# A change to a kernel

A Trainium2 kernel in raw Bass. Each change is traced through the code before it is run; then its result is given, and at the end why.

## The inputs

From the reference program:

~~~python
D_MODEL = 1024
BATCH = 1
SEQ = 256
DEPTH = 2
BLOCK = 128
HEAD_DIM = 64
N_HEADS_FOX = 16
N_HEADS_DIL = 16
WIDTH_FOX = N_HEADS_FOX * HEAD_DIM
WIDTH_DIL = N_HEADS_DIL * HEAD_DIM
DIL_PATTERNS = ((128, 1), (512, 4), (2048, 16))
N_HEADS_RET = 4
RET_QK_DIM = 256
RET_V_DIM = 512
RET_CHUNK = 128
ROT_BASE = 10000.0
EPS = 1e-6
NEG = -1e30
N_EVEN = (DEPTH + 1) // 2
N_ODD = DEPTH // 2
EVEN_IN = 4 * WIDTH_FOX + N_HEADS_FOX + 4 * WIDTH_DIL
EVEN_MIX = WIDTH_FOX + WIDTH_DIL
ODD_IN = 2 * N_HEADS_RET * RET_QK_DIM + 2 * N_HEADS_RET * RET_V_DIM
ODD_MIX = N_HEADS_RET * RET_V_DIM
f32 = jnp.float32
N_HEADS = 8
N_KV = 2
HPG = N_HEADS // N_KV
ATTN_W = N_HEADS * HEAD_DIM
KV_W = N_KV * HEAD_DIM
CONV_CH = D_MODEL - ATTN_W
CONV_W = 3
D_MIX = ATTN_W + CONV_CH
CMP_BLOCK = 32
CMP_STRIDE = 16
CMP_HIDDEN = 256
SEL_BLOCK = 64
SEL_TOPN = 16
WINDOW = 512
WIN_QBLOCK = 128
SEL_QCHUNK = 64
D_FF = 2816
N_EXPERTS = 8
TOP_K = 2
D_FF_EXPERT = 1408
N_DENSE = (DEPTH + 1) // 2
def setup_inputs(seed=0):
    out = dict(first_inputs(seed))
    for name, value in second_inputs(seed + 1).items():
        if name != "x":
            out[name + "_2"] = value
    return out
def setup_inputs(seed=0):
    import zlib
    import numpy as np
    out = dict(_drawn_inputs(seed))
    spreads = {}
    factors = {'even_norm': 4.29, 'cmp_pos_2': 4.638, 'cmp_b1_2': 8.0, 'cmp_b2_2': 8.0, 'odd_norm': 8.0}
    for name, (base, spread) in spreads.items():
        noise = np.random.default_rng([zlib.crc32(name.encode()), seed]).standard_normal(out[name].shape)
        drawn = base * np.exp(spread * noise) if base else spread * noise
        out[name] = jnp.asarray(drawn.astype(out[name].dtype))
    for name, factor in factors.items():
        out[name] = (out[name] * factor).astype(out[name].dtype)
    return out
~~~

## The kernel

This version passes the check below. Parts that the changes do not touch are left out, as marked.

~~~python
from contextlib import ExitStack
import numpy as np
import concourse.bass as bass
from concourse import mybir
P = 128
S = 256
NT = S // P
D = 1024
KD = D // P
SLOT = 2048
RING, RING_BEFORE = 3, 4
HD = 64
AHEAD = 3
HF = 16
RH, RQK, RV = 4, 256, 512
NH, NKV = 8, 2
NCMP = 15
CB, CS = 32, 16
DEPTH = 2
FT = 22
# ... lines 21 to 24 left out
SCALE = HD ** -0.5
ALPHA = (2 * DEPTH) ** 0.25
EPS, LN_EPS = 1e-6, 1e-5
# ... lines 28 to 31 left out
AX = mybir.AxisListType
EV_V, EV_G = (0, 20), (24, 28)
EV_OUT = 32
OD_V, OD_QK, OD_G, OD_OUT = 40, 48, 56, 64
L_IN = (72, 124)
I_KC, I_Q, I_KS, I_U, I_W1, I_C, I_B = 2, (1, 4), 3, (5, 7), (6, 8, 10, 11), (9, 12), (13, 14)
# ... lines 38 to 43 stand in the diff
PLACES_BEFORE = 2
PLACE = [s % PLACES_BEFORE for s in range(MOE)] + PAIR_PLACES * (PAIRS + 1)
def ring_of(s):
    return RING_BEFORE if s < MOE else RING
L_BANK = {I_U[0]: 2, I_U[1]: 1, I_C[0]: 2, I_C[1]: 1, I_B[0]: 2, I_B[1]: 1, **{m: 0 for m in I_W1}}
def bank_of(s):
    for a0 in L_IN:
        if s - a0 in L_BANK:
            return (a0 + L_BANK[s - a0]) % 3
    return s % 3
# ... lines 54 to 126 left out
class Ticks:
    def __init__(self, eng, sem):
        self.eng, self.sem, self.n = eng, sem, 0
    def __call__(self, ins):
        ins.then_inc(self.sem, 1)
        self.n += 1
    def sync(self):
        self.eng.wait_ge(self.sem, self.n)
def build(nc, a, out):
    ctx = ExitStack()
    with ctx:
        def sb(name, shape, dt=F32):
            return ctx.enter_context(nc.sbuf_tensor(name, shape, dt))
        def sem(name):
            return ctx.enter_context(nc.semaphore(name))
        raw = [sb(f"raw{j}", [P, SLOT]) for j in range(RING_BEFORE)]
        raw_end = nc.sbuf_base
        w_hi = [sb(f"w_hi{j}", [P, SLOT], F32R) for j in range(RING)]
# ... lines 145 to 151 stand in the diff
        x = sb("x", [P, NT, D])
        const = sb("const", [P, N_CONST])
        vec = sb("vec", [P, N_VEC])
        small = sb("small", [P, KD, 3, 2, 24], F32R)
        small_hi, small_lo = (small[:, :, :, j, :] for j in range(2))
        arena_at = nc.sbuf_base
        arena = sb("arena", [P, 8192])
        raw.append(nc.alloc_sbuf_tensor_at("raw_in_arena", [P, SLOT], F32, offset=arena_at + 4 * 4096))
        prob_at = nc.sbuf_base
        prob = sb("prob", [P, 2 * AHEAD, 384])
        o_room = sb("o_room", [P, 512])
        probT = sb("probT", [P, 2, 384])
        stat = sb("stat", [P, 2 * AHEAD, 6])
        tiny = sb("tiny", [P, 256])
        part_at = nc.sbuf_base
        part = sb("part", [P, 2, 512])
        fox_rows = nc.alloc_sbuf_tensor_at("fox_rows", [P, S], F32R, offset=part_at)
        fox_pick = sb("fox_pick", [P, HF], F32R)
        extra = sb("extra", [P, N_EXTRA])
# ... lines 171 to 178 left out
        end_rows = y_spare[1][:, :, :].rearrange("p a b -> p (a b)")[:, FT * P:FT * P + 2 * D]
# ... lines 180 to 214 left out
        g_ps = [ctx.enter_context(nc.psum_tensor(f"g_ps{j}", [P, 512], F32)) for j in range(3)]
        a_ps = [ctx.enter_context(nc.psum_tensor(f"a_ps{j}", [P, 512], F32)) for j in range(4)]
# ... lines 217 to 222 left out
        def rounded(name, at, shape):
            return nc.alloc_sbuf_tensor_at(name, [P, *shape], F32R, offset=at)
# ... lines 225 to 228 left out
        t_hi, t_lo = (u.rearrange("p a b -> p (a b)")[:, FT * P:FT * P + NT * D].rearrange("p (a b) -> p a b", a=NT)
                      for u in (y_hi[:, :, :], y_lo[:, :, :]))
        ym_hi, ym_lo = (u.rearrange("p a b -> p (a b)")[:, 0:FT * P].rearrange("p (a b) -> p a b", a=FT)
                        for u in (y_hi[:, :, :], y_lo[:, :, :]))
        gate_of = extra[:, 448:450]
        row_of = sb("row_of", [P, 2], mybir.dt.int32)
# ... lines 235 to 242 left out
        loops = sb("loops", [1, 2], mybir.dt.int32)
# ... lines 244 to 246 left out
        def gate_view(s):
            flat = prob[:, :, :].rearrange("p a b -> p (a b)")
            return flat[:, (s % 3) * 512:(s % 3 + 1) * 512]
# ... lines 250 to 252 left out
        def gate_of_unit(u):
            return gate_view(u)[:, 0:S].rearrange("p (m c) -> p m c", m=2)
        def unit_half(u, which):
            return g_ps[u % 3][:, :].rearrange("p (m g c) -> p m g c", m=2, g=2)[:, :, which, :]
        ident = const[:, C_ID:C_ID + P]
        raw_in = [sem(f"raw_in{j}") for j in range(PLACES)]
        hi_done, lo_done = sem("hi_done"), sem("lo_done")
        used = sem("used")
        g_free = [sem(f"g_free{j}") for j in range(3)]
        ident_in, const_in, vec_in, small_in = sem("ident_in"), sem("const_in"), sem("vec_in"), sem("small_in")
        x_in = [sem("x_in0"), sem("x_in1")]
        extra_in, rows_in, w2_in = sem("extra_in"), sem("rows_in"), sem("w2_in")
        odd_gain_in = sem("odd_gain_in")
        small_hi_done, small_done = sem("small_hi_done"), sem("small_done")
        act_own, dve_own, pool_own = sem("act_own"), sem("dve_own"), sem("pool_own")
        root_in, root_done = sem("root_in"), sem("root_done")
# ... lines 269 to 275 stand in the diff
        tr_done, pv_done, o_free = (sem(n) for n in ("tr_done", "pv_done", "o_free"))
        pt_done = [sem("pt_even"), sem("pt_odd")]
        gate_done, y_made, y_split = sem("gate_done"), sem("y_made"), sem("y_split")
        y_last_hi = sem("y_last_hi")
        r_sc, r_dec, r_out, r_norm, r_tr, r_hi, r_lo = (
            sem("r_" + n) for n in ("sc", "dec", "out", "norm", "tr", "hi", "lo"))
# ... lines 282 to 302 left out
        g_nth = {s: sum(1 for r in g_slots if r < s and bank_of(r) == bank_of(s)) for s in g_slots}
# ... lines 304 to 311 left out
        def pairs_even(b):
            q_, k_, v_ = qkv[b]
            at_k, at_v = (8, 0) if b == 0 else (16, EV_V[1])
            def copied(s):
                return (g_free[bank_of(s)], g_nth[s] + 1)
            return [dict(q=[q_[b0:b0 + 64, p, :] for b0 in (0, 64)], k=[k_[b0:b0 + 64, p, :] for b0 in (0, 64)],
                         v=[[v_[t][:, HD * h:HD * h + HD] for t in range(NT)] for h in (2 * p, 2 * p + 1)],
                         mask="dil" if b else "causal", fox=None if b else 2 * p, gate=None, group=p,
                         first=True, last=True, k_ready=copied(at_k + p // 2),
# ... lines 321 to 366 left out
        def _(sp):
            def load(s, to, turn=0):
                if LAST_THERE[to] is not None:
                    sp.wait_ge(lo_done, LAST_THERE[to] + 1 + turn)
# ... lines 371 to 407 left out
        def _(pool):
# ... lines 409 to 423 left out
            def split_y(made, count, src, at, n, turn=0):
# ... lines 425 to 427 left out
                pool.wait_ge(pool_own, own.n + FT * turn)
# ... lines 429 to 438 left out
            def load_rows(i):
                pool.dma_start(gain_of(i), a["rows"][i - 2, 0]).then_inc(rows_in, 16)
                for b in range(2):
                    pool.dma_start(bias_of(i, b), a["rows"][i - 2, 1][:, 512 * b:512 * b + 512]).then_inc(rows_in, 16)
            def load_both_rows(i):
                pool.dma_start(view(5120 if i == 2 else 4096, (2, D)),
                               a["rows"][i - 2].rearrange("a p d -> p a d")).then_inc(rows_in, 16)
# ... lines 446 to 466 left out
            for l in range(DEPTH):
# ... lines 468 to 489 left out
                else:
# ... lines 491 to 508 left out
                    pool.dma_start(end_rows.rearrange("p (a d) -> p a d", a=2),
                                   a["rows"][4].rearrange("a p d -> p a d")).then_inc(rows_in, 16)
# ... lines 511 to 517 left out
        def _(pe):
# ... lines 519 to 529 left out
            def keep_busy(n, j, free):
                pe.wait_ge(g_free[j], free)
# ... lines 532 to 536 left out
            def weights(s, shape):
                kw = dict(zip("kc", shape))
                return pick((w_hi[w_place(s)], w_lo[w_place(s)]), lambda t: t[:, :].rearrange("p (k c) -> p k c", **kw))
            def rows_slot(s, amid=None):
                pe.wait_ge(lo_done, s + 1)
                if g_nth[s] > 0:
                    pe.wait_ge(g_free[bank_of(s)], g_nth[s])
                w = weights(s, (KD, S))
                for m in range(2):
                    if m and amid:
                        amid()
                    for k in range(KD):
                        mm = parts_mm(g_ps[bank_of(s)][:, m * S:(m + 1) * S],
                                      pick(w, lambda t: t[:, k, m * P:(m + 1) * P]),
                                      pick(from_x, lambda t: t[:, k, :]), k == 0, k == KD - 1)
                mm.then_inc(used, 1)
# ... lines 553 to 562 left out
            def out_slot(s, order, n, rows_ready=None):
                pe.wait_ge(lo_done, s + n + 1)
# ... lines 565 to 567 left out
            def out_tail(i, s, order, first, second, ready):
                end = len(order) - 1
                for t, slots in enumerate((first, second)):
                    for n in slots:
                        pe.wait_ge(lo_done, s + n + 1)
# ... lines 573 to 580 left out
            def turn_rows_of(i, t, b):
                rows = z if i < 2 else x
# ... lines 583 to 596 left out
            def wide_free(s, t):
                if g_nth[s + t] > 0:
                    pe.wait_ge(g_free[bank_of(s + t)], g_nth[s + t])
            def wide_slot(s, half):
                pe.wait_ge(lo_done, s + half + 1)
# ... lines 602 to 606 left out
            def wide_part(i, s, half):
                def part_of(t, ks):
                    if t == 0 and ks[0] == 0:
                        pe.wait_ge(lo_done, s + half + 1)
# ... lines 611 to 618 left out
            def token_part(i, s):
                def part_of(t, ks):
                    if t == 0 and ks[0] == 0:
                        pe.wait_ge(lo_done, s + 1)
                        if g_nth[s] > 0:
                            pe.wait_ge(g_free[bank_of(s)], g_nth[s])
# ... lines 625 to 669 left out
            def attention(jobs, a0, outs_read, between, l_of=None):
                def scores(i, jb):
# ... lines 672 to 676 left out
                    if jb["mask"] == "cmp":
                        for t in range(NT):
                            for p in range(NH // 2):
                                at, g = (4 * t + p) * NCMP, p // 2
                                for h in range(2):
                                    rows = slice(64 * h, 64 * h + 64)
# ... lines 683 to 711 left out
                def values(i, jb):
# ... lines 713 to 718 left out
                    if jb["mask"] == "cmp":
                        two = cmp_banks(l_of)
                        for bank, count in two:
                            pe.wait_ge(g_free[bank], count)
# ... lines 723 to 745 left out
            def plain_half(s, half):
                w = weights(s, (KD, S))
                if s < 2:
                    pe.wait_ge((half_lo, lo_done)[half], s + 1)
                elif half == 0:
                    pe.wait_ge(lo_done, s + 1)
                if half == 0 and g_nth[s] > 0:
                    pe.wait_ge(g_free[bank_of(s)], g_nth[s])
# ... lines 754 to 821 left out
            for s in range(OD_QK, OD_QK + 8):
                rows_slot(s)
            wide_slot(OD_G, 0)
            pe.wait_ge(r_qk, 8)
            for h in range(RH):
# ... lines 827 to 838 left out
                sT, hv = prob[:, 4 + h % 2, :], slice(h * RV, (h + 1) * RV)
# ... lines 840 to 857 left out
                if n == 3:
                    pe.wait_ge(r_ev, 8)
                pe.wait_ge(r_lo, 2 * OUT_ODD[n][0] + 2)
                out_slot(OD_OUT, OUT_ODD, n)
                if n < 2:
                    turn_outputs(6 + n)
# ... lines 864 to 873 stand in the diff
                            for t in range(NT):
                                tr = turned(o_ps[:, j * S + t * P:j * S + (t + 1) * P], part[:, j, t * P:(t + 1) * P])
                        tr.then_inc(ff_tr, 1)
                def down(c, t, n):
                    w = weights(s0 + FT + c, (2, D))
                    for k in range(2):
                        mm = parts_mm(out_bank(t, n)[:, :],
                                      pick(from_y, lambda u: u[:, 2 * c + k, t * P:(t + 1) * P]),
                                      pick(w, lambda u: u[:, k, n * 512:(n + 1) * 512]), c == 0 and k == 0,
                                      c == FT // 2 - 1 and k == 1)
                    return mm
                tiles = [(t, n) for t in range(NT) for n in range(2)]
                tail = range(FT // 2 - FFN_TAIL, FT // 2)
                for c in range(FT // 2 - FFN_TAIL):
                    pe.wait_ge(lo_done, s0 + FT + c + 1)
                    pe.wait_ge(y_split, Y_FFN + 2 * c + 2)
                    for t, n in tiles:
                        mm = down(c, t, n)
                    mm.then_inc(used, 1)
                pe.wait_ge(y_split, Y_FFN + FT)
                for n in range(2):
                    for c in tail:
                        pe.wait_ge(lo_done, s0 + FT + c + 1)
# ... lines 897 to 908 left out
            for l in range(DEPTH):
                s0 = L_IN[l]
                token_parts = [token_part(2 + 2 * l, s0 + m) for m in (0, I_Q[0])]
# ... lines 912 to 915 left out
                rows_slot(s0 + I_KC)
                pe.wait_ge(q_copied, l + 1)
                for m in range(2):
                    for t in range(NT):
                        at = m * S + t * P
                        tr = turned(g_ps[bank_of(s0 + I_Q[0])][:, at:at + P], q_rows[:, t, m * P:(m + 1) * P])
                tr.then_inc(q_turned, 1)
                fold_rows(1 + l)
                for s in (s0 + I_KS, s0 + I_Q[1]):
                    rows_slot(s)
                def compress(kind, h):
                    s, j = s0 + I_W1[2 * kind + h], kv_turn(l)[0]
                    if kind == 0 and h == 0:
                        pe.wait_ge(xc_split, l + 1)
                        pe.wait_ge(g_free[j], kv_turn(l)[1])
                    pe.wait_ge(lo_done, s + 1)
                    wh, wl = weights(s, (KD, S))
                    for k in range(KD):
                        out_, row = slice(kind * S, (kind + 1) * S), 16 * kind + KD * h + k
                        pe.matmul(g_ps[j][0:60, out_], xs[:, row, :, :].rearrange("p b c -> p (b c)"), wh[:, k, :],
                                  start=kind == 0 and h == 0 and k == 0, stop=False, skip_group_check=True)
# ... lines 937 to 956 left out
                def between(i):
# ... lines 958 to 964 left out
                    if i == STEP_OUT[0]:
                        pe.wait_ge(mx_done, 2 * (A_L[l] + 9))
                        pe.wait_ge(lo_done, L_WO[l] + 1)
# ... lines 968 to 970 left out
                    if i == STEP_OUT[1]:
                        for h in range(2):
                            pe.wait_ge(pt_done[h], A_L[l] + 9)
                        pe.wait_ge(lo_done, L_WO[l] + 2)
# ... lines 975 to 1026 left out
            def gate_up(i, earlier):
                pe.wait_ge(m_xlo, (4 if earlier else 2) + 4 * i)
                for u in range(UNITS):
                    bank = g_ps[u % 3]
# ... lines 1031 to 1034 left out
                    for half in range(2):
                        s = MOE + 2 * u + half
                        pe.wait_ge(lo_done, s + 1 + 33 * i)
# ... lines 1038 to 1062 left out
            def down(i, last):
# ... lines 1064 to 1068 left out
                for c in range(UNITS - 2 if last else UNITS):
                    s = MOE + FT + c
                    pe.wait_ge(lo_done, s + 1 + 33 * i)
# ... lines 1072 to 1099 left out
                for n in range(2):
                    for c in (UNITS - 2, UNITS - 1):
                        pe.wait_ge(lo_done, MOE + FT + c + 1 + 33 * i)
# ... lines 1103 to 1121 left out
        def _(act):
# ... lines 1123 to 1131 left out
            def ahead(s, turn=0):
                if s < MOE - RING_BEFORE:
                    split_hi(s + RING_BEFORE, turn, s + RING_BEFORE)
                elif s >= MOE - RING:
                    split_hi(s + RING, turn, s + RING + 33 * turn)
            def copy_slot(s, dst):
                act.wait_ge(used, s + 1)
                src = g_ps[bank_of(s)][:, :].rearrange("p (a b) -> p a b", a=2)
                act.activation(dst, src, ACT.Copy).then_inc(g_free[bank_of(s)], 1)
# ... lines 1141 to 1146 left out
            def attention(jobs, a0, between, group_copy=None):
                def exps(i, h):
# ... lines 1149 to 1155 left out
                    for t, (at, keys) in enumerate(spans(jobs[i])):
                        pr = prob[:, slot, at:at + keys]
                        ins = act.activation(pr, pr, ACT.Exp, bias=stat[:, slot, t:t + 1], scale=-1.0,
                                             accum_out=stat[:, slot, 2 + t:3 + t])
                    ins.then_inc(ex_done, 1)
# ... lines 1161 to 1184 left out
            def even_slot(s, prepare=True):
# ... lines 1186 to 1188 left out
                if s >= EV_G[0]:
                    ins = act.activation(gate_even(s - EV_G[0]), g_ps[bank_of(s)][:, :], ACT.Silu)
                elif b and m >= 8:
                    if s % 2:
                        for t in range(NT):
                            r = s - 1 + t
                            ins = act.activation(qkv[1][2][t][:, (m - 8) // 2 * 512:(m - 8) // 2 * 512 + 512],
                                                 g_ps[bank_of(r)][:, :], ACT.Copy)
                            ins.then_inc(g_free[bank_of(r)], 1)
                    ahead(s)
                    return
                elif s - EV_V[b] in range(4):
                    for t in range(NT):
                        ins = act.activation(qkv[b][2][t][:, m % 4 * S:(m % 4 + 1) * S], src[:, t, :], ACT.Copy,
                                             scale=tiny[:, 228 + t:229 + t] if s < 4 else 1.0)
                else:
                    which = m // 4 - (1 if b == 0 else 0)
                    ins = act.activation(qkv[b][which][:, 2 * (m % 4):2 * (m % 4) + 2, :], src, ACT.Copy)
                ins.then_inc(g_free[bank_of(s)], 1)
# ... lines 1208 to 1227 left out
            for b in range(2):
                act.wait_ge(zT_made, 4 * b + 4)
                act.activation(x_hi[:, 4 * b:4 * b + 4, :], xT[:, 4 * b:4 * b + 4, :], ACT.Copy).then_inc(n_hi, 2)
# ... lines 1231 to 1250 left out
            for b in (0, 64):
                ins = act.activation(fox_rows[b:b + HF, :], a_ps[1][0:HF, 0:S], ACT.Copy, scale=-1.0 / SCALE)
            ins.then_inc(f_hi, 1)
# ... lines 1254 to 1267 left out
            for m in range(8):
                if m % 2:
                    act.wait_ge(used, OD_V + m + 1)
                    for t in range(NT):
                        j = bank_of(OD_V + m - 1 + t)
                        act.activation(rv[:, t, (m - 1) * S:(m + 1) * S], g_ps[j][:, :], ACT.Copy).then_inc(g_free[j], 1)
# ... lines 1274 to 1277 left out
            def gate_slot(u):
                act.wait_ge(used, OD_G + u + 1)
                for e in ((u - 1, u) if u % 2 else ()):
# ... lines 1281 to 1283 left out
                    act.activation(gate_view(s), g_ps[bank_of(s)][:, :], ACT.Silu).then_inc(g_free[bank_of(s)], 1)
# ... lines 1285 to 1316 left out
            for l in range(DEPTH):
                s0 = L_IN[l]
                j = bank_of(s0)
                act.wait_ge(used, s0 + 1)
                act.activation(sv[:, :, :, :].rearrange("p t b d -> p t (b d)"), g_ps[j][:, :].rearrange("p (a b) -> p a b", a=2),
                               ACT.Copy).then_inc(g_free[j], 1)
                j = bank_of(s0 + I_Q[0])
                act.wait_ge(used, s0 + I_Q[0] + 1)
                act.activation(q_rows, g_ps[j][:, :].rearrange("p (a b) -> p a b", a=2), ACT.Copy).then_inc(q_copied, 1)
# ... lines 1326 to 1330 left out
                act.activation(sq[:, 0:2, :], g_ps[j][:, :].rearrange("p (a b) -> p a b", a=2), ACT.Copy).then_inc(g_free[j], 1)
# ... lines 1332 to 1338 left out
                for g in range(NKV):
                    for d in range(2):
                        ins = act.activation(skd[64 * d:64 * d + 64, :, g, :],
                                             g_ps[bank_of(s)][64 * g:64 * g + 64, :].rearrange("p (a b) -> p a b", a=2),
                                             ACT.Copy)
                ins.then_inc(g_free[bank_of(s)], 1)
# ... lines 1345 to 1347 left out
                def gelus():
                    act.wait_ge(hid_turned, l + 1)
                    act.wait_ge(z_pad, 2 + l)
                    for kind in range(2):
                        for m in range(2):
                            b1 = V_B1 + 4 * l + 2 * kind + m
                            c = 2 * kind + m
                            src = g_ps[kv_turn(l)[0]][:, c * 64:c * 64 + 30]
                            if kind == 0:
                                act.activation(hid[:, 0, m, :], src, ACT.Gelu_apprx_tanh, bias=vec[:, b1:b1 + 1])
                            else:
                                src = src.rearrange("p (g c) -> p g c", g=2)
                                for g in range(NKV):
                                    ins = act.activation(hid_v[:, m, g, :, 0:NCMP],
                                                         src[:, g, :].unsqueeze(1).to_broadcast([P, 4, NCMP]),
                                                         ACT.Gelu_apprx_tanh, bias=vec[:, b1:b1 + 1])
                    ins.then_inc(hid_done, 1)
                def between(i):
                    if i == STEP_GELU:
                        gelus()
                    for m in L_STEPS.get(i, ()):
                        if m in I_U:
                            k = 2 * I_U.index(m)
                            copy_slot(s0 + m, cu[:, k:k + 2, :])
                            continue
                        if m == I_B[1]:
                            for j in range(2):
                                s = s0 + I_B[j]
                                act.wait_ge(g_free[bank_of(s)], g_nth[s] + 1)
                                act.activation(y_hi[:, 4 + 2 * j:6 + 2 * j, :],
                                               part[:, j, :].rearrange("p (a b) -> p a b", a=2), ACT.Copy).then_inc(c_hi, 1)
                        if m == I_W1[-1]:
                            act.wait_ge(used, s0 + m + 1)
                            act.activation(hid_rows, g_ps[kv_turn(l)[0]][0:60, :], ACT.Copy).then_inc(hid_copied, 1)
                        ahead(s0 + m)
# ... lines 1383 to 1393 left out
                    if not (l and t):
                        ahead(L_WO[l] + 2 + t)
                    if l:
                        act.wait_ge(n_h, 4 * i + 2 * t + 2)
                        act.activation(t_hi[:, t, :], x[:, t, :], ACT.Copy).then_inc(m_thi, 1)
                if l:
# ... lines 1400 to 1405 stand in the diff
                                       g_ps[bank_of(s)][:, :].rearrange("p (t g c) -> p t g c", t=2, g=2)[:, :, 0, :],
                                       ACT.Silu).then_inc(gate_done, 1)
                    else:
                        act.activation(gate_view(s)[:, 0:S], g_ps[bank_of(s)][:, 0:S], ACT.Silu).then_inc(gate_done, 1)
                if l == 0:
                    for m in range(2):
                        hidden(m)
# ... lines 1413 to 1424 stand in the diff
                    ahead(FFN_DOWN + 9)
                    hi_x(4, 1)
                    ahead(FFN_DOWN + 10)
                else:
                    def next_x(q, count, bank=o_ps):
                        act.wait_ge(m_x, count)
                        act.activation(x_hi[:, 2 * q:2 * q + 2, :], bank[:, :].rearrange("p (a b) -> p a b", a=2),
# ... lines 1432 to 1440 left out
                    def gate_up(i):
                        for u in range(UNITS):
# ... lines 1443 to 1447 left out
                            act.activation(gate_of_unit(u), unit_half(u, 0), ACT.Silu).then_inc(m_silu, 1)
                            ahead(s + 1, i)
                    def down(i, last):
                        for c in range(UNITS):
                            if c < 2:
                                y_high(UNITS - 2 + c, i)
                            if last and c == 4:
                                act.wait_ge(m_turn_sel, 1)
                                act.activation(back[:, :, :], o_ps[:, :].rearrange("p (a b) -> p a b", a=2), ACT.Copy)
                            if c == 6:
                                high_out(0, i, last)
                            if not (last and c >= 8):
                                ahead(MOE + FT + c, i)
                            if c in GATHER and not last:
                                q = GATHER.index(c)
                                next_x(q, 5 + q + 4 * i)
                        high_out(1, i, last)
                    def high_out(e, i, last=False):
                        ends_alone = last and e == 1
                        if not ends_alone:
                            act.wait_ge(used, MOE + FT + (6 if e == 0 else 11) + 33 * i)
                        act.wait_ge(m_back, 1 + i)
                        for n in range(2):
                            if ends_alone and n == 0:
                                act.wait_ge(m_first, 1)
                            elif ends_alone:
                                act.wait_ge(used, MOE + FT + 11 + 33 * i)
# ... lines 1475 to 1488 left out
        def _(dve):
            own = Ticks(dve, dve_own)
            def split_lo(s, turn, slot):
# ... lines 1492 to 1496 left out
                dve.tensor_tensor(w_lo[w_place(s)][:, :], raw[PLACE[s]][:, :], w_hi[w_place(s)][:, :].bitcast(F32),
                                  ALU.subtract).then_inc(lo_done, 1)
            def ahead(s, turn=0):
                if s < MOE - RING_BEFORE:
                    split_lo(s + RING_BEFORE, turn, s + RING_BEFORE)
                elif s >= MOE - RING:
                    split_lo(s + RING, turn, s + RING + 33 * turn)
# ... lines 1504 to 1528 left out
            def ready(i, t):
# ... lines 1530 to 1532 left out
                if i < 2:
                    ins = dve.tensor_scalar(a_, squares[0], squares[1], EPS, ALU.add, ALU.add)
                else:
# ... lines 1536 to 1539 left out
                    if i == 2:
                        ins = dve.scalar_tensor_tensor(a_, tiny[:, 248 + t:249 + t], LN_EPS, var, ALU.mult, ALU.add)
                    else:
                        ins = dve.tensor_scalar(a_, var, LN_EPS, None, ALU.add)
                ins.then_inc(root_in, 1)
# ... lines 1545 to 1553 left out
            def finish(i, t):
# ... lines 1555 to 1557 left out
                for b in range(2):
                    if i < 2:
                        ins = dve.scalar_tensor_tensor(z[:, t, cols(b)], x[:, t, cols(b)], y, gain_of(i)[:, cols(b)],
                                                       ALU.mult, ALU.mult)
                    else:
                        ins = dve.scalar_tensor_tensor(x[:, t, cols(b)], x[:, t, cols(b)], y, bias_of(i, b),
                                                       ALU.mult, ALU.add)
                    ins.then_inc(n_h, 1)
            def low_half(i, t, b):
# ... lines 1567 to 1569 left out
                dve.tensor_tensor(x_lo[part_x], out_bank(t, b)[:, :].rearrange("p (a b) -> p a b", a=4),
                                  x_hi[part_x].bitcast(F32), ALU.subtract).then_inc(n_lo, 1)
# ... lines 1572 to 1745 left out
            def attention(jobs, a0, group_out, between, before={}):
# ... lines 1747 to 1765 left out
                def largest(i, jb):
# ... lines 1767 to 1771 left out
                    for h in range(2):
# ... lines 1773 to 1775 left out
                        for t, (at, keys) in enumerate(spans(jb)):
                            ins = dve.tensor_tensor_reduce(prob[:, slot, at:at + keys], a_ps[h][:, at:at + keys],
                                                           table[:, at:at + keys], -SCALE, 3e38, ALU.add, ALU.min,
                                                           stat[:, slot, t:t + 1])
                        ins.then_inc(mx_done, 1)
                def inverse_sums(i, jb):
# ... lines 1782 to 1792 left out
                    for h in range(2):
                        for t, (at, keys) in enumerate(spans(jb)):
                            pr = prob[:, slots.start + h, at:at + keys]
                            ins = dve.tensor_scalar(pr, pr, stat[:, slots.start + h, 4 + t:5 + t], None, ALU.mult)
                    ins.then_inc(p_done, 1)
# ... lines 1798 to 1821 left out
            for b in range(2):
# ... lines 1823 to 1828 left out
                dve.tensor_tensor(w_lo[0][:, half], raw[0][:, half], w_hi[0][:, half].bitcast(F32),
                                  ALU.subtract).then_inc((half_lo, lo_done)[b], 1)
            for b in range(2):
                half = slice(b * SLOT // 2, (b + 1) * SLOT // 2)
                dve.wait_ge((half_hi, hi_done)[b], 2)
                dve.tensor_tensor(w_lo[1][:, half], raw[1][:, half], w_hi[1][:, half].bitcast(F32),
                                  ALU.subtract).then_inc((half_lo, lo_done)[b], 1)
# ... lines 1836 to 1880 left out
            for b in (0, 64):
                ins = dve.scalar_tensor_tensor(fox_rows[b + 32:b + 32 + HF, :], a_ps[1][0:HF, 0:S], -1.0 / SCALE,
                                               fox_rows[b:b + HF, :].bitcast(F32), ALU.mult, ALU.subtract)
            ins.then_inc(f_c8, 1)
            for s in range(8, 12):
                ahead(s)
            def even_y(u, o):
                s = EV_G[0] + u
                dve.wait_ge(g_free[bank_of(s)], g_nth[s] + 1)
# ... lines 1890 to 1918 left out
            for s in range(OD_QK, OD_QK + 8):
# ... lines 1920 to 1925 left out
                dve.tensor_tensor(ss, ps, sin, ALU.mult).then_inc(g_free[j], 1)
                own.sync()
                dve.wait_ge(g_free[j], g_nth[s] + 1)
# ... lines 1929 to 1938 left out
            def gate_slot(u):
                s = OD_G + u
                dve.wait_ge(r_norm, u // 2 + 1)
                dve.wait_ge(g_free[bank_of(s)], g_nth[s] + 1)
                dst = rv[:, u % 2, u // 2 * RV:(u // 2 + 1) * RV]
                dve.tensor_tensor(dst, dst, gate_view(s), ALU.mult).then_inc(r_y, 1)
# ... lines 1945 to 1949 left out
            for h in range(RH):
# ... lines 1951 to 1955 left out
                for t in range(NT):
                    ins = dve.tensor_scalar(rv[:, t, h * RV:(h + 1) * RV], a_ps[1 + t][:, :],
                                            tiny[:, 192 + 2 * t:193 + 2 * t], y[:, t:t + 1], ALU.subtract, ALU.mult)
                ins.then_inc(r_norm, 1)
# ... lines 1960 to 1972 left out
            for l in range(DEPTH):
                s0 = L_IN[l]
                for m in (0, I_Q[0]):
                    ahead(s0 + m)
                def blocks(s):
                    ps = g_ps[bank_of(s)][:, :].rearrange("p (a b) -> p a b", a=2)
                    dve.wait_ge(used, s + 1)
                    for g in range(NKV):
                        for par in range(2):
                            to = slice(64 * par, 64 * par + 64)
                            for half in range(2):
# ... lines 1984 to 1987 left out
                                ins = dve.tensor_tensor(xc[to, :, ks, g * NCMP:(g + 1) * NCMP], src,
                                                        pos[:, :, ks].unsqueeze(3).to_broadcast([64, 2, 8, NCMP]), ALU.add)
                            ins.then_inc(xc_made, 1)
                    dve.wait_ge(xc_made, 4 * (l + 1))
                    dve.tensor_scalar(tiny[:, 250:251], tiny[:, 192:193], 0.0, None, ALU.mult).then_inc(g_free[bank_of(s)], 1)
# ... lines 1993 to 2003 left out
                def gated_input(s, ps, k):
                    dve.wait_ge(used, s + 1)
                    u = s0 + I_U[k // 2]
                    dve.wait_ge(g_free[bank_of(u)], g_nth[u] + 1)
                    dve.tensor_tensor(cz[:, k:k + 2, 2:2 + S], ps, cu[:, k:k + 2, :], ALU.mult).then_inc(g_free[bank_of(s)], 1)
                    dve.wait_ge(g_free[bank_of(s)], g_nth[s] + 1)
                def taps(k):
                    yp = part[:, k // 2, :].rearrange("p (a b) -> p a b", a=2)
# ... lines 2012 to 2020 left out
                def gated_taps(s, ps, k):
                    yp = part[:, k // 2, :].rearrange("p (a b) -> p a b", a=2)
                    dve.wait_ge(used, s + 1)
                    dve.tensor_tensor(yp, yp, ps, ALU.mult).then_inc(g_free[bank_of(s)], 1)
                def between(i):
                    for m in L_STEPS.get(i, ()):
                        s = s0 + m
                        ps = g_ps[bank_of(s)][:, :].rearrange("p (a b) -> p a b", a=2)
# ... lines 2029 to 2046 left out
                def keys_and_values():
                    j, _ = kv_turn(l)
                    dve.wait_ge(kv_full, l + 1)
                    dve.tensor_scalar(kc2[:, :], g_ps[j][:, 0:30], vec[:, V_B2K + l:V_B2K + l + 1], None,
                                      ALU.add).then_inc(kc_done, 1)
                    for h in range(4):
                        rows = slice(32 * h, 32 * h + 32)
                        ins = dve.tensor_tensor(
                            vcb[rows, :, h // 2, HD * (h % 2):HD * (h % 2) + HD],
                            g_ps[j][rows, 128:256].rearrange("p (a b) -> p a b", a=2),
                            vec[rows, V_B2V + 64 * l:V_B2V + 64 * (l + 1)].unsqueeze(1).to_broadcast([32, 2, HD]), ALU.add)
                    ins.then_inc(g_free[j], 1)
# ... lines 2059 to 2063 left out
                banks = [g_ps[b] for b, _ in cmp_banks(l)]
                for j in range(2):
                    two = soT[:, 2 * j:2 * j + 2, :]
                    dve.tensor_tensor(two, banks[j][:, :].rearrange("p (a b) -> p a b", a=2), two, ALU.add).then_inc(s_sum, 1)
                for j in range(2):
                    dve.wait_ge(s_hi, 2 * l + j + 1)
                    dve.tensor_tensor(y_lo[:, 2 * j:2 * j + 2, :], soT[:, 2 * j:2 * j + 2, :],
                                      y_hi[:, 2 * j:2 * j + 2, :].bitcast(F32), ALU.subtract).then_inc(s_lo, 1)
                i = 3 + 2 * l
# ... lines 2073 to 2083 stand in the diff
                                          g_ps[j][:, :].rearrange("p (t g c) -> p t g c", t=2, g=2)[:, :, 1, :],
                                          ALU.mult).then_inc(g_free[j], 1)
                    else:
                        dve.tensor_tensor(yp, gate_view(s)[:, 0:S], g_ps[j][:, S:2 * S], ALU.mult).then_inc(g_free[j], 1)
                if l == 0:
                    for m in range(2):
                        hidden(m)
                    for m in range(2):
                        ahead(FFN_IN + m)
                    for m in range(2, FT):
                        if m == 2:
# ... lines 2095 to 2100 stand in the diff
                        ahead(s)
                    scaled_norm(4, FFN_DOWN + 8, [(o_full, O_FULL[4] + j + 1) for j in range(3)] + [(used, FFN_DOWN + 11)])
                    continue
                router()
                select(slice(0, 2), None)
                round_counts()
                ahead(L_WO[1] + 2)
                def next_x(q, count, bank=o_ps):
                    dve.wait_ge(m_xhi, count)
                    dve.tensor_tensor(x_lo[:, 2 * q:2 * q + 2, :], bank[:, :].rearrange("p (a b) -> p a b", a=2),
                                      x_hi[:, 2 * q:2 * q + 2, :].bitcast(F32), ALU.subtract).then_inc(m_xlo, 1)
# ... lines 2112 to 2142 left out
                def down(i, last):
                    for c in range(UNITS):
                        if c < 2:
                            y_low(UNITS - 2 + c, i)
                        if c == 0 and not last:
# ... lines 2148 to 2296 left out
~~~

## The check

Each version is built for the chip and then run in the instruction-level simulator with its race detector on. The run must end, and the outputs must be finite and agree with the reference within bounds. A version can fail by a data race, a semaphore race, a deadlock, NaN or inf, wrong values, a read of memory that it has not written, or a refusal by the build. The simulator fills memory that was never written with NaN and refuses most reads of bytes that still belong to an earlier tile.

## Change 1, to the kernel above

~~~diff
--- before.py
+++ after.py
@@ -38,6 +38,7 @@
 L_WO = (87, 139)
 FFN_IN, FFN_DOWN = 91, 113
 MOE = 143
+FF_WIDE = range(2, FT - 2)
 N_SLOTS = MOE + PAIRS * 33
 PLACES = 5
 PAIR_PLACES = [0, 1, 2, 3, 4] * 5 + [0, 1, 2, 3] * 2
@@ -145,7 +146,9 @@
         w_lo = [sb(f"w_lo{j}", [P, SLOT], F32R) for j in range(RING)]
         for group, j in ((w_hi, 2), (w_lo, 3)):
             group.append(nc.alloc_sbuf_tensor_at(f"w_in_raw{j}", [P, SLOT], F32R, offset=raw_end - 4 * SLOT * (RING_BEFORE - j)))
+        x_at = nc.sbuf_base
         x_hi, x_lo = sb("x_hi", [P, KD, S], F32R), sb("x_lo", [P, KD, S], F32R)
+        x_two = nc.alloc_sbuf_tensor_at("x_two", [P, 2, KD, S], F32R, offset=x_at)
         y_at = nc.sbuf_base
         y_hi, y_lo = sb("y_hi", [P, FT, S], F32R), sb("y_lo", [P, FT, S], F32R)
         y_spare = [nc.alloc_sbuf_tensor_at(f"y_spare{j}", [P, FT, S], F32, offset=y_at + 4 * FT * S * j) for j in range(2)]
@@ -269,7 +272,7 @@
         xT_in = [sem("xT_in0"), sem("xT_in1")]
         u_hi, u_lo, half_hi, half_lo, zT_made = (sem(n) for n in ("u_hi", "u_lo", "half_hi", "half_lo", "zT_made"))
         n_h, n_tr, n_hi, n_lo, o_full = sem("n_h"), sem("n_tr"), sem("n_hi"), sem("n_lo"), sem("o_full")
-        ff_tr, ff_hi = sem("ff_tr"), sem("ff_hi")
+        ff_tr, ff_hi, ff_sum = sem("ff_tr"), sem("ff_hi"), sem("ff_sum")
         narrow_full = sem("narrow_full")
         f_in, f_exp, f_ln, f_log, f_cum, f_hi, f_c8 = (sem("f_" + n) for n in ("in", "exp", "ln", "log", "cum", "hi", "c8"))
         sc_full, mx_done, ex_done, p_done = (sem(n) for n in ("sc_full", "mx_done", "ex_done", "p_done"))
@@ -864,10 +867,25 @@
             pe.wait_ge(r_lo, 8)
             tail = range(8 - OD_TAIL, 8)
             out_tail(2, OD_OUT, OUT_ODD, tail, tail, lambda n: None)
+            def both_slot(s, m):
+                pe.wait_ge(lo_done, s + 1)
+                pe.wait_ge(g_free[bank_of(s)], g_nth[s])
+                hi, lo = weights(s, (KD, S))
+                for which, bank in enumerate((g_ps[bank_of(s)], a_ps[m % 4])):
+                    rows = slice(which * P, (which + 1) * P)
+                    for k in range(KD):
+                        pe.matmul(bank[:, :].rearrange("p (a c) -> p a c", a=2), hi[:, k, rows], x_two[:, :, k, :],
+                                  start=k == 0, stop=False, skip_group_check=True)
+                        mm = pe.matmul(bank[:, 0:S], lo[:, k, rows], x_hi[:, k, :],
+                                       start=False, stop=k == KD - 1, skip_group_check=True)
+                mm.then_inc(used, 1)
             def feed_forward(s0):
                 begin(3, token_part(3, s0), token_part(3, s0 + 1))
                 for m in range(2, FT):
-                    rows_slot(s0 + m)
+                    if m in FF_WIDE:
+                        both_slot(s0 + m, m)
+                    else:
+                        rows_slot(s0 + m)
                     if m == 2:
                         for j in range(2):
                             pe.wait_ge(g_free[(s0 + j) % 3], g_nth[s0 + j] + 1)
@@ -1400,6 +1418,10 @@
                     ahead(L_WO[l] + 3)
                 def hidden(m):
                     s = FFN_IN + m
+                    if m in FF_WIDE:
+                        act.wait_ge(ff_sum, m - FF_WIDE.start + 1)
+                        act.activation(gate_view(s)[:, 0:S], gate_view(s)[:, 0:S], ACT.Silu).then_inc(gate_done, 1)
+                        return
                     act.wait_ge(used, s + 1)
                     if m < 2:
                         act.activation(gate_view(s)[:, 0:S].rearrange("p (t c) -> p t c", t=2),
@@ -1413,12 +1435,15 @@
                     for m in range(2):
                         ahead(FFN_IN + m)
                     for m in range(2, FT):
-                        hidden(m)
+                        if m in FF_WIDE:
+                            ahead(FFN_IN + m)
                         if m == 2:
                             act.wait_ge(ff_tr, 1)
                             act.activation(y_hi[:, 0:2, :], o_ps[:, :].rearrange("p (a b) -> p a b", a=2),
                                            ACT.Copy).then_inc(ff_hi, 1)
-                        ahead(FFN_IN + m)
+                        hidden(m)
+                        if m not in FF_WIDE:
+                            ahead(FFN_IN + m)
                     for s in range(FFN_DOWN, FFN_DOWN + 9):
                         ahead(s)
                     hi_x(4, 0)
@@ -2073,11 +2098,24 @@
                 ahead(L_WO[l])
                 scaled_norm(i, L_WO[l] + 1, [(o_full, O_FULL[i] + 1), (o_full, O_FULL[i] + 2),
                                              (used, L_WO[l] + 3), (used, L_WO[l] + 4)])
+                def sums(m):
+                    s = FFN_IN + m
+                    dve.wait_ge(used, s + 1)
+                    for which, bank in enumerate((g_ps[bank_of(s)], a_ps[m % 4])):
+                        ins = dve.tensor_reduce(gate_view(s)[:, which * S:(which + 1) * S],
+                                                bank[:, :].rearrange("p (a c) -> p c a", a=2), AX.X, ALU.add)
+                        if which == 0:
+                            ins.then_inc(ff_sum, 1)
+                        else:
+                            own(ins)
                 def hidden(m):
                     s = FFN_IN + m
                     j, yp = s % 3, part[:, m % 2, 0:S]
                     dve.wait_ge(gate_done, m + 1)
                     dve.wait_ge(y_split, Y_FFN + m - 1)
+                    if m in FF_WIDE:
+                        dve.tensor_tensor(yp, gate_view(s)[:, 0:S], gate_view(s)[:, S:2 * S], ALU.mult).then_inc(g_free[j], 1)
+                        return
                     if m < 2:
                         dve.tensor_tensor(yp.rearrange("p (t c) -> p t c", t=2),
                                           gate_view(s)[:, 0:S].rearrange("p (t c) -> p t c", t=2),
@@ -2095,6 +2133,12 @@
                             dve.wait_ge(ff_hi, 1)
                             dve.tensor_tensor(y_lo[:, 0:2, :], o_ps[:, :].rearrange("p (a b) -> p a b", a=2),
                                               y_hi[:, 0:2, :].bitcast(F32), ALU.subtract).then_inc(y_split, 2)
+                        if m in FF_WIDE:
+                            sums(m)
+                            ahead(FFN_IN + m)
+                            own.sync()
+                            hidden(m)
+                            continue
                         hidden(m)
                         ahead(FFN_IN + m)
                     for s in range(FFN_DOWN, FFN_DOWN + 8):
~~~

### Trace

1. The hunks, in order.
 - Constants: `FF_WIDE = range(2, FT - 2)`, with FT = 22, is m = 2..19, or 18 slots.
 - SBUF: `x_two` [P,2,KD,S] F32R is laid over x_hi and x_lo at `x_at`.
 - Semaphore: `ff_sum`.
 - PE: `both_slot` writes g_ps[bank_of(s)] and `a_ps[m % 4]`, and `feed_forward` uses it for wide m.
 - ACT: wide `hidden` does Silu in place on `gate_view(s)[:, 0:S]` after `ff_sum`; `ahead` moves in front of it.
 - DVE: `sums(m)` reduces both banks into the two halves of `gate_view(s)`; wide `hidden` multiplies the halves. The loop becomes sums, ahead, sync, hidden.

2. Does `x_two` cover the right bytes? x_hi is 8*256*4 = 8192 bytes per partition and x_lo follows with 8192. `x_two` is 2*8*256*4 = 16384 bytes from `x_at`, so index 0 is x_hi and index 1 is x_lo. It is an alias and adds no space. The bytes are written under the old names as F32R before the first wide slot, as `rows_slot` already needed.

3. Is the arithmetic the same? The hi matmul has [P,2,256] = 512 moving columns and 512 fp32 outputs, one full bank. Columns 0:256 get hi·x_hi, and columns 256:512 get hi·x_lo. The lo matmul adds lo·x_hi to 0:256. At k = 0 the first matmul has start=True and covers the bank, so the PSUM page's bit rule makes every later write add. The reduce adds the two halves. `which` 0 and 1 take weight columns 0:128 and 128:256, matching m = 0 and 1 of `rows_slot`, so they are gate and up. Only the 0:S range sees a stop; the Trainium skill says `last_mm` has no observable effect, and `skip_group_check=True` is given.

4. Are the new operands legal? Each tensor_reduce takes one PSUM fp32 input viewed [P,256,2] and writes [P,256] SBUF fp32. ACT then reads and writes SBUF in place, and the last multiply has two SBUF inputs from partition 0. The positional order of `tensor_reduce` is not visible in any printed call.

5. Do the semaphore counts fit? For m = 2, DVE raises `ff_sum` to 1 and ACT waits for 2-2+1 = 1. For m = 10 ACT waits for 9, and for m = 19 for 18; DVE supplies one per m. `gate_done` is 2 after m = 0 and 1, then 3 at m = 2, and DVE waits for m+1 = 3. The up half is covered by `own(ins)` and `own.sync()` before the multiply reads it.

6. Can the moved `ahead` deadlock? At m = 2, s = 93, ACT does split_hi(97), which replaces slot 93 in a ring of four. The splitting body is left out, but `for s in range(FFN_DOWN, FFN_DOWN + 9): ahead(s)` calls it with no outer `used` wait. Slot 93's matmuls need only lo_done 94, from ahead(89). PE then turns `part` into o_ps, ACT copies and raises ff_hi, DVE passes ff_hi, runs sums(2), then split_lo(97), which ACT has fed. ACT's Silu waits on ff_sum 1, already ahead of DVE's gate_done wait. No cycle. Middle trip m = 10: both engines need only used 102, then the same order.

7. Is `gate_view` reused too early? s = 96 (m = 5) and s = 93 (m = 2) share view 0. sums(5) waits used 97; PE's both_slot(5) waited g_free[0] for m = 2, which hidden(2) raises after reading both halves. For m = 20 ACT writes view 0 after used 112, and PE had waited for hidden(17). Closed by `pe.wait_ge(g_free[bank_of(s)], g_nth[s])`.

8. Is `a_ps[m % 4]` reused too early inside the wide loop? m = 6 writes a_ps[2], last used by m = 2. It waits on bank 97 % 3 = 1, last freed by hidden(3), after sums(2) on DVE and its own.sync. So the four-deep rotation is covered by a three-deep wait. For m = 2..5 the earlier readers of these banks made x_hi and x_lo, which PE must have before these matmuls; `begin` itself is left out.

9. What writes the a_ps banks next, after the wide loop? `down(c, t, n)` writes `out_bank(t, n)`, four accumulators, with start=True at c = 0, k = 0. The definition of `out_bank` is left out. There are eight banks: three g_ps, four a_ps and o_ps. In the MoE `down` phase, `next_x` reads o_ps by default while the outputs accumulate, and the g_ps banks serve the units, so the four output tiles are likely a_ps[0..3].
 The last users: m = 16, 17, 18, 19 hold a_ps[0], [1], [2], [3].

10. What does PE wait for between both_slot(19) and down(0, ...)?
 - rows_slot(111), m = 20: lo_done 112, from ahead(107); g_free[0] for s = 108, m = 17.
 - rows_slot(112), m = 21: lo_done 113, from ahead(108); g_free[1] for s = 109, m = 18.
 - down c = 0: `pe.wait_ge(lo_done, s0 + FT + c + 1)` = 114, which is split_lo(113), done by ahead(109) in DVE's trip m = 18; and `pe.wait_ge(y_split, Y_FFN + 2 * c + 2)` = Y_FFN+2, which m = 0 and 1 satisfy.
 The printed text from `tr.then_inc(ff_tr, 1)` to the c loop is unbroken, so there is no other wait.

11. Do any of these imply that sums(19) has read a_ps[3]? DVE's order is sums(18), split_lo(113), sync, hidden(18), sums(19), split_lo(114), hidden(19). The latest DVE event PE has waited for is hidden(18), which stands before sums(19). Only c = 1 waits lo_done 115, from split_lo(114) after sums(19); yet all four tiles of c = 0 are written first. Bank 2 (s = 110) has no later waiter before `down`.
 So the write of a_ps[3] by c = 0 and DVE's second reduce of m = 19 are ordered by nothing. Before the change, a_ps had no reader in this loop, which made the weak waits enough. The PSUM page says TensorE write against VectorE read on one bank × quadrant is an error, and the engines are otherwise unsynchronised.

12. Does timing hide it? PE has rows_slot(21), 48 or so matmuls, between hidden(18)'s signal and `down`, so the read may well finish first and values may be right. That is no order, and a detector that follows semaphores reports it.

13. Weighing. The arithmetic, aliasing, counts and loop rotation close. The open fault is a_ps[3] overwritten by the first down trip with no wait on sums(19). A deadlock or a refusal has no line behind it. The residual doubt is the unseen `out_bank` map and whether the detector notices an access that the schedule happens to separate. The forecast is a data race.

Verdict before the run: it fails with a data race (chance of passing: 14 in 100).

### Result

The version read memory that it had not written, or went out of bounds.

~~~text
RuntimeError: Attempt to read data for sbuf tensor x_two_51 (id: 20) accessed memory that's potentially conflicting with
  - x_hi (line 140, 
~~~

## Trying a fix

The simulator refuses a read through `x_two_51` (id 20) because its bytes may conflict with `x_hi`; line 140 belongs to `x_hi`, and the message is cut there. `x_two` is a second allocation over both tensors: index 0 covers bytes 0 to 8191 from `x_at`, index 1 the next 8192. ACT writes `x_hi` and DVE writes `x_lo`; nothing writes `x_two`, yet `both_slot` reads `x_two[:, :, k, :]`. Step 2 took the shared bytes for enough. The repair must give writes and reads one owner, so `x_two` becomes the allocation and the old names its slices, as with `small_hi` and `small_lo`. Step 11's missing wait stands behind this fault: `hidden(19)` raises `g_free` after both reduces are finished, so PE waits for that before `down`.

~~~diff
--- before.py
+++ after.py
@@ -147,7 +147,6 @@
         for group, j in ((w_hi, 2), (w_lo, 3)):
             group.append(nc.alloc_sbuf_tensor_at(f"w_in_raw{j}", [P, SLOT], F32R, offset=raw_end - 4 * SLOT * (RING_BEFORE - j)))
-        x_at = nc.sbuf_base
-        x_hi, x_lo = sb("x_hi", [P, KD, S], F32R), sb("x_lo", [P, KD, S], F32R)
-        x_two = nc.alloc_sbuf_tensor_at("x_two", [P, 2, KD, S], F32R, offset=x_at)
+        x_two = sb("x_two", [P, 2, KD, S], F32R)
+        x_hi, x_lo = (x_two[:, j, :, :] for j in range(2))
         y_at = nc.sbuf_base
         y_hi, y_lo = sb("y_hi", [P, FT, S], F32R), sb("y_lo", [P, FT, S], F32R)
@@ -903,4 +902,6 @@
                 tiles = [(t, n) for t in range(NT) for n in range(2)]
                 tail = range(FT // 2 - FFN_TAIL, FT // 2)
+                last_wide = s0 + FF_WIDE.stop - 1
+                pe.wait_ge(g_free[bank_of(last_wide)], g_nth[last_wide] + 1)
                 for c in range(FT // 2 - FFN_TAIL):
                     pe.wait_ge(lo_done, s0 + FT + c + 1)
~~~

One tensor of 16384 bytes per partition replaces two of 8192, so the space and later offsets stay equal. Every printed use of `x_hi` and `x_lo` indexes three dimensions, which a slice allows. The new wait asks for slot 110's own increment, and `hidden(19)` needs nothing from `down`, so no cycle forms. Left-out uses of the two names, and the unread-before part of the run after the first wide slot, hold the remaining risk. Chance of passing: 77 in 100.

The patched version passed the check.

The pass confirms one owner for the bytes; the patched version was not run on a chip. Addresses and arithmetic are unchanged there, so that part only meets the check's rule. The added wait rests on the left-out `out_bank`, was not tested alone, and holds all four first tiles until `hidden(19)`, though `sums(19)` would do. "Every printed use" indexing three dimensions is unproven: `x_hi[part_x]` has its index left out.

## Why change 1 failed

The rule, from the message and the stated check, is that most reads of bytes still belonging to another tensor are refused, this matmul's among them, even where the values there are the wanted ones. Before the change, PE read each half under the name by which it had been written, as `rows_slot` still does. On a chip the overlay would read the same bytes: only the checker objects to it. The order of `sums(19)` before `down` is another matter, which the failing run stopped without testing.

The trace in hindsight. Step 2 went wrong: it noted that the bytes "are written under the old names as F32R before the first wide slot" and closed there. The check's own text, which refuses "most reads of bytes that still belong to an earlier tile", and the absence of any write to `x_two` in the diff that brings in the name would have shown the refusal. It is met at m = 2, long before the `down` matmuls, so it also ranks first.

Step 13 carried the error on: it counted the aliasing among the parts that close and did not weigh a refused read in the simulator, though the `alloc_sbuf_tensor_at("x_two", ...)` line pointed to one. The verdict so named the wrong kind of failure.

Step 6 said that slot 93's matmuls "need only lo_done 94", but `both_slot` also waits on `g_free[bank_of(s)]`. That count is owed by earlier slots, so the conclusion of no cycle is not affected.

Steps 9 to 11 named a second fault, the write of `a_ps[3]` with nothing ordering it after `sums(19)`. It rests on the left-out `out_bank`. The patched version orders the two, since `hidden(19)` raises `g_free` after `own.sync()`. Whether the simulator would have reported the unordered pair was not run.

Step 12's "48 or so matmuls" between `hidden(18)` and `down` rests on the body of `parts_mm`, which is not printed.

To carry over. When a change lays a new tensor over live ones with `alloc_sbuf_tensor_at` and reads through the new name, check that the bytes it reads were last written under that name; otherwise this simulator refuses most such reads, and views of a single tensor avoid it.
